# A change to a kernel

A Trainium2 kernel in Tile for eight cores. Each change is traced through the code before it is run; then its result is given, and at the end why.

## The inputs

From the reference program:

~~~python
D_MODEL = 1024
BATCH = 1
SEQ = 256
DEPTH = 1
D_RNN = 1024
RNN_BLOCKS = 16
RNN_BW = D_RNN // RNN_BLOCKS
CONV_W = 4
LRU_C = 8.0
N_HEADS = 8
HEAD_DIM = 128
D_ATT = N_HEADS * HEAD_DIM
KV_RANK = 256
IDX_HEADS = 8
IDX_DIM = 64
TOPK_MAX = 256
Q_BLOCK = 128
N_BUCKETS = 32
MAX_DIST = 128
N_EXPERTS = 16
N_GROUPS = 4
EXPERTS_PER_GROUP = N_EXPERTS // N_GROUPS
TOP_K_EXPERTS = 2
D_EXPERT = 512
ALPHA = (2 * DEPTH) ** 0.25
BETA = (8 * DEPTH) ** -0.25
LN_EPS = 1e-5
RMS_EPS = 1e-6
SPLITS = (D_RNN, D_RNN, D_ATT, KV_RANK, IDX_HEADS * IDX_DIM, IDX_DIM, IDX_HEADS, D_MODEL, D_MODEL)
D_IN = sum(SPLITS)
SPLIT_AT = tuple(int(v) for v in np.cumsum(SPLITS)[:-1])
kernel_name = "hybrid_rglru_dsa_groupmoe_deepnorm"
_drawn_inputs = setup_float32
def setup_float32(seed: int = 0) -> dict:
    key = jax.random.key(0)
    ks = jax.random.split(key, 24)
    f32 = jnp.float32
    L = DEPTH
    def nrm(k, shape, scale):
        return jax.random.normal(k, shape, f32) * scale
    u = jax.random.uniform(ks[9], (L, D_RNN), f32, 0.9, 0.999)
    a0 = u ** (1.0 / LRU_C)
    lru_lambda = jnp.log(a0) - jnp.log1p(-a0)
    return {
        "x": nrm(ks[0], (BATCH, SEQ, D_MODEL), 1.0),
        "w_in": nrm(ks[1], (L, D_MODEL, D_IN), D_MODEL ** -0.5),
        "conv_w": nrm(ks[2], (L, CONV_W, D_RNN), CONV_W ** -0.5),
        "conv_b": nrm(ks[3], (L, D_RNN), 0.01),
        "lru_wa": nrm(ks[4], (L, RNN_BLOCKS, RNN_BW, RNN_BW), RNN_BW ** -0.5),
        "lru_ba": nrm(ks[5], (L, D_RNN), 0.01),
        "lru_wx": nrm(ks[6], (L, RNN_BLOCKS, RNN_BW, RNN_BW), RNN_BW ** -0.5),
        "lru_bx": nrm(ks[7], (L, D_RNN), 0.01),
        "lru_lambda": lru_lambda,
        "kv_norm": 1.0 + nrm(ks[8], (L, KV_RANK), 0.02),
        "w_uk": nrm(ks[10], (L, N_HEADS, KV_RANK, HEAD_DIM), KV_RANK ** -0.5),
        "w_uv": nrm(ks[11], (L, N_HEADS, KV_RANK, HEAD_DIM), KV_RANK ** -0.5),
        "proj_rnn": nrm(ks[12], (L, D_RNN, D_MODEL), D_RNN ** -0.5),
        "proj_att": nrm(ks[13], (L, D_ATT, D_MODEL), D_ATT ** -0.5),
        "w_out": nrm(ks[14], (L, D_MODEL, D_MODEL), BETA * D_MODEL ** -0.5),
        "ln1_g": 1.0 + nrm(ks[15], (L, D_MODEL), 0.02),
        "ln1_b": nrm(ks[16], (L, D_MODEL), 0.01),
        "w_router": nrm(ks[17], (D_MODEL, N_EXPERTS), D_MODEL ** -0.5),
        "router_bias": nrm(ks[18], (N_EXPERTS,), 0.01),
        "exp_w_gate": nrm(ks[19], (L, N_EXPERTS, D_MODEL, D_EXPERT), D_MODEL ** -0.5),
        "exp_w_up": nrm(ks[20], (L, N_EXPERTS, D_MODEL, D_EXPERT), D_MODEL ** -0.5),
        "exp_w_down": nrm(ks[21], (L, N_EXPERTS, D_EXPERT, D_MODEL), BETA * D_EXPERT ** -0.5),
        "ln2_g": 1.0 + nrm(ks[22], (L, D_MODEL), 0.02),
        "ln2_b": nrm(ks[23], (L, D_MODEL), 0.01),
        "rel_bias": nrm(jax.random.fold_in(key, 99), (N_BUCKETS, N_HEADS), 0.1),
    }
def setup_float32(seed=0):
    import zlib
    import numpy as np
    out = dict(_drawn_inputs(seed))
    spreads = {}
    factors = {'conv_b': 11.475,
     'lru_ba': 192.604,
     'lru_bx': 64.0,
     'kv_norm': 8.0,
     'ln2_g': 22.71,
     'ln2_b': 46.606,
     'rel_bias': 4.384,
     'ln1_b': 3.211}
    for name, (base, spread) in spreads.items():
        noise = np.random.default_rng([zlib.crc32(name.encode()), seed]).standard_normal(out[name].shape)
        drawn = base * np.exp(spread * noise) if base else spread * noise
        out[name] = __import__('jax').numpy.asarray(drawn.astype(out[name].dtype))
    for name, factor in factors.items():
        out[name] = (out[name] * factor).astype(out[name].dtype)
    return out
def setup_inputs():
    return {k: jnp.asarray(v).astype(jnp.bfloat16) for k, v in setup_float32(0).items()}
~~~

## The kernel

This version passes the check below. Parts that the changes do not touch are left out, as marked.

~~~python
import math
import ml_dtypes
import numpy as np
import concourse.bass as bass
from concourse import mybir
BF = mybir.dt.bfloat16
F16 = mybir.dt.float16
F32 = mybir.dt.float32
A = mybir.ActivationFunctionType
Op = mybir.AluOpType
G8 = [list(range(8))]
ALPHA = 2.0 ** 0.25
NEG = -1.0e30
IMM = -3.0e38
O_XR, O_GR, O_Q, O_CKV, O_QI, O_KI, O_WI, O_GA, O_GB = 0, 1024, 2048, 3072, 3328, 3840, 3904, 3912, 4936
ALLC = ("core_a", "core_b", "hbm")
def input_shard_spec():
    return {
        "conv_w": (None, None, ALLC), "conv_b": (None, ALLC),
        "lru_wa": (None, ALLC, None, None), "lru_wx": (None, ALLC, None, None),
        "lru_ba": (None, ALLC), "lru_bx": (None, ALLC), "lru_lambda": (None, ALLC),
        "w_uk": (None, ALLC, None, None), "w_uv": (None, ALLC, None, None),
        "proj_rnn": (None, None, ALLC), "proj_att": (None, None, ALLC),
        "w_out": (None, ALLC, None), "rel_bias": (None, ALLC),
        "exp_w_gate": (None, ALLC, None, None), "exp_w_up": (None, ALLC, None, None),
        "exp_w_down": (None, ALLC, None, None),
    }
def _buckets():
    d = np.arange(256)
    large = 16 + (np.log(np.maximum(d, 1).astype(np.float32) / np.float32(16))
                  / np.float32(math.log(8.0)) * np.float32(16)).astype(np.int32)
    return np.where(d < 16, d, np.minimum(large, 31))
# ... lines 33 to 67 left out
def kernel(tc, ins, outs):
    nc = tc.nc
    SP = nc.sync
    def after(inst, on):
        tc.add_manual_dep(inst.ins, on.ins.name,
                          mybir.DependencyInfo(mybir.DependencyClass.NoSync, mybir.DependencyReason.DATA))
    class Ordered:
        def __init__(self, eng):
            self.eng, self.last = eng, None
        def __getattr__(self, name):
            fn = getattr(self.eng, name)
            def call(*a, **k):
                r = fn(*a, **k)
                if self.last is not None:
                    after(r, self.last)
                self.last = r
                return r
            return call
    V, S, P, T = Ordered(nc.vector), Ordered(nc.scalar), Ordered(nc.gpsimd), Ordered(nc.tensor)
# ... lines 87 to 93 left out
    d_skew = nc.dram_tensor("d_skew", [128 * 512], BF)
    def gate(inst, on):
        tc.add_manual_dep(inst.ins, on.ins.name,
                          mybir.DependencyInfo(mybir.DependencyClass.Sync, mybir.DependencyReason.DATA))
    with tc.sbuf_pool(name="sb", bufs=1) as sb, tc.psum_pool(name="ps", bufs=7) as psp, \
            tc.psum_pool(name="psw", bufs=1) as psw:
        def bank(shape, dt=F32):
            return psp.tile(shape, dt, name="bank", tag="bank")
        _n = [0]
        def st(shape, dt, name=None):
            _n[0] += 1
            return sb.tile(shape, dt, name=name or f"t{_n[0]}", tag=name or f"t{_n[0]}")
        qx = st([64, 8, 32], F32, "qx")
        mk = st([128, 2, 256], BF, "mk")
        yra = st([128, 8, 256], F16, "yra")
# ... lines 109 to 114 left out
        xs = st([128, 2, 1024], BF, "xs")
        idb = st([128, 128], BF, "idb")
        w_q64 = st([128, 8, 64], BF, "w_q64")
        w_kw = st([128, 8, 72], BF, "w_kw")
        junk = st([128, 4], F32, "junk")
        win = ins["w_in"][0].rearrange("(k p) n -> p k n", p=128)
        SP.dma_start(out=xs[:, 0], in_=ins["x"][0, 0:128, :])
        S.dma_start(out=xs[:, 1], in_=ins["x"][0, 128:256, :])
        P.memset(junk[:], 1.0)
        P.memset(idb[:], 0.0)
        P.affine_select(out=idb[:], in_=idb[:], compare_op=Op.not_equal, fill=1.0, base=0, pattern=[[-1, 128]],
                        channel_multiplier=1)
        pid = SP.partition_id()
        pidv = nc.vector.partition_id()
        c0 = st([128, 416], BF, "c0")
        S.dma_start(out=c0[:], in_=d_c0[:, :])
        oh = st([33, 512], BF, "oh")
        S.dma_start(out=oh[:], in_=d_oh[:, :])
        rel = st([33, 1], BF, "rel")
        P.memset(rel[:], NEG)
        P.dma_start(out=rel[0:32, :], in_=ins["rel_bias"][:, :])
        SP.dma_start(out=w_q64[:], in_=win[:, :, bass.ds(pid * 64 + O_QI, 64)])
        SP.dma_start(out=w_kw[:], in_=win[:, :, O_KI:O_KI + 72])
        prm = st([10, 128], BF, "prm")
        P.dma_start(out=prm[0:4, :], in_=ins["conv_w"][0])
        P.dma_start(out=prm[4:5, :], in_=ins["conv_b"][:, :])
        P.dma_start(out=prm[5:6, :], in_=ins["lru_ba"][:, :])
        P.dma_start(out=prm[6:7, :], in_=ins["lru_bx"][:, :])
        P.dma_start(out=prm[7:8, :], in_=ins["lru_lambda"][:, :])
        P.dma_start(out=prm[8:10, :], in_=ins["kv_norm"][0].rearrange("(a b) -> a b", a=2))
        w_xr = st([128, 8, 128], BF, "w_xr")
        SP.dma_start(out=w_xr[:], in_=win[:, :, bass.ds(pid * 128 + O_XR, 128)])
        cau = st([32, 256], F32, "cau")
        SP.dma_start(out=cau[:], in_=d_cau[bass.ds(pid, 1)].rearrange("o p f -> (o p) f"))
        wab = st([128, 2, 64], BF, "wab")
# ... lines 150 to 155 left out
        hm8, i4, dqs = c0[64:72, 0:256], c0[:, 256:288], c0[0:4, 288:416]
        selt, ltri, ones16, iota = c16[:, 0:64], c16[:, 64:192], c16[:, 192:320], c16[:, 320:576]
        with tc.collective(replica_groups=G8, sems=12, shared_outs=[
                qx[:], mk[:], yra[:], yaa[:], rs1[:], x1a[:], cwa[:], rs2[:], fin[:]]) as cc:
            sems = list(cc.sems)
            def send(k, dst, src, **kw):
                return cc.remote_dma_broadcast_einops(dst, src, remote_sem=sems[k], **kw)
            wz = st([128, 512], BF, "wz")
            V.memset(wz[:], 0.0)
            warm = psw.tile([128, 512], F32, name="warm", tag="warm")
            def keep(n, w=512):
                for _ in range(n):
                    T.matmul(warm[:, 0:w], wz[:, 0:128], wz[:, 0:w], start=True, stop=True)
# ... lines 169 to 173 left out
            P.tensor_copy(idf[:], idb[:])
            xT = st([128, 8, 256], BF, "xT")
            for t in range(2):
                pt = bank([128, 8, 128], BF)
                for k in range(8):
                    T.transpose(pt[:, k], xs[:, t, k * 128:(k + 1) * 128], idb[:])
                V.tensor_copy(xT[:, 0:5, t * 128:(t + 1) * 128], pt[:, 0:5])
                S.copy(xT[:, 5:8, t * 128:(t + 1) * 128], pt[:, 5:8])
            def colmm(w, m=128):
                pb = bank([128, 256])
                for k in range(8):
                    T.matmul(pb[0:m], w[:, k], xT[:, k], start=(k == 0), stop=(k == 7))
                return pb
# ... lines 187 to 189 left out
            i0 = send(0, qx[:], qi[:].rearrange("p s t j -> p s (t j)"), rearrange="R p (S o) n -> S p (R o) n")
            cc.wait_inc(sems[0], i0, acquire=[qx[:]])
            pk = colmm(w_kw, 72)
            ki = st([64, 256], F32, "ki")
# ... lines 194 to 204 left out
            V.tensor_copy(wv[64:72], pk[64:72].rearrange("p (t s j) -> p t s j", t=2, s=8)[:, :, bass.ds(pidv, 1), :])
            pv = st([128, 10], F32, "pv")
            V.tensor_copy(pv[:], pp[:])
            bv = st([128, 512], BF, "bv")
            V.tensor_copy(bv[:], pbv[:])
            S.activation(out=sp4[:, 0:1], in_=pv[:, 7:8], func=A.Softplus, scale=-1.0)
            pw = bank([128, 2, 32])
            for t in range(2):
                T.matmul(pw[:, t], hm32[64:72, t * 128:(t + 1) * 128], wv[64:72].rearrange("p t o j -> p (t o j)"),
                         start=True, stop=True)
            wsel = st([128, 2, 32], F32, "wsel")
            V.scalar_tensor_tensor(out=wsel[:], in0=pw[:], scalar=0.125 * 8.0 ** -0.5,
                                   in1=i4.unsqueeze(1).to_broadcast([128, 2, 32]), op0=Op.mult, op1=Op.mult)
            def wload(name, off, n):
                w = st([128, 8, n], BF, name)
                return w, SP.dma_start(out=w[:], in_=win[:, :, bass.ds(pid * n + off, n)])
            w_ckv = st([128, 8, 256], BF, "w_ckv")
            gate(SP.dma_start(out=w_ckv[:], in_=win[:, :, O_CKV:O_CKV + 256]), g_x0)
            gate(SP.dma_start(out=wuk[:], in_=ins["w_uk"][0, 0].rearrange("(k p) d -> p k d", p=128)), g_x0)
            gate(SP.dma_start(out=wuv[:], in_=ins["w_uv"][0, 0].rearrange("(k p) d -> p k d", p=128)), g_x0)
            w_gr, ld = wload("w_gr", O_GR, 128)
            gate(ld, g_x0)
            ld = SP.dma_start(out=d_skew[:].rearrange("(p f) -> p f", p=128), in_=bv[:])
            gate(ld, g_x0)
            w_q, ld = wload("w_q", O_Q, 128)
            gate(ld, g_x0)
            bs = st([128, 2, 256], BF, "bs")
            sk = d_skew[0:128 * 511].rearrange("(p f) -> p f", p=128)
            for t in range(2):
                SP.dma_start(out=bs[:, t], in_=sk[:, 255 - 128 * t:511 - 128 * t])
            w_ga, ld = wload("w_ga", O_GA, 128)
            gate(ld, g_x0)
            w_gb, ld = wload("w_gb", O_GB, 128)
            gate(ld, g_x0)
            own = st([128, 64], BF, "own")
# ... lines 240 to 250 left out
            for i, k in enumerate(("ln1_g", "ln1_b")):
                gate(SP.dma_start(out=lnp_c[i * 8:(i + 1) * 8, :], in_=ins[k][0].rearrange("(a b) -> a b", a=8)), g_x0)
            gate(SP.dma_start(out=p_r[:], in_=ins["proj_rnn"][0].rearrange("(p k) n -> p k n", p=128)), g_x0)
            rl = st([128, 2, 256], F32, "rl")
            for t in range(2):
                psc = bank([128, 256])
                T.matmul(psc[:], qx[:, 4 * t:4 * t + 4].rearrange("p a b -> p (a b)"), ki[:], start=True, stop=True)
                if t == 0:
                    S.activation(out=rl[:, t], in_=psc[:], func=A.Relu)
                else:
                    V.tensor_scalar(out=rl[:, t], in0=psc[:], scalar1=0.0, scalar2=None, op0=Op.max)
            S.activation(out=sp4[:, 3:4], in_=sp4[:, 0:1], func=A.Tanh)
            P.tensor_scalar(out=sp4[:, 1:2], in0=sp4[:, 0:1], scalar1=4.0, scalar2=None, op0=Op.mult)
            P.tensor_scalar(out=sp4[:, 2:3], in0=sp4[:, 0:1], scalar1=-4.0, scalar2=None, op0=Op.mult)
            pss = bank([32, 256])
            for t in range(2):
                T.matmul(pss[:], wsel[:, t], rl[:, t], start=(t == 0), stop=(t == 1))
            sc = st([32, 256], F32, "sc")
            V.tensor_tensor(out=sc[:], in0=pss[:], in1=cau[:], op=Op.add)
            hb = st([128, 2], F32, "hb")
            dg = st([128, 4, 128], F16, "dg")
            side = [lambda: V.tensor_scalar(out=hb[:], in0=pv[:, 5:7], scalar1=0.5, scalar2=None, op0=Op.mult)]
            side += [lambda k=k: V.tensor_scalar(out=dg[:, k], in0=idh[:], scalar1=pv[:, k:k + 1], scalar2=None, op0=Op.mult)
                     for k in range(4)]
            for r in range(8):
                m8 = st([32, 8], F32, f"m8_{r % 2}")
                V.max(out=m8[:], in_=sc[:])
                if side:
                    side.pop()()
                V.match_replace(out=sc[:], in_to_replace=m8[:], in_values=sc[:], imm_value=IMM)
            msk = st([32, 256], BF, "msk")
            g_mk = V.tensor_scalar(out=msk[:], in0=sc[:], scalar1=IMM, scalar2=NEG, op0=Op.not_equal, op1=Op.mult)
            inc = 0
            for t in range(2):
                inc += send(1, mk[:, t], msk[t * 16:t * 16 + 16, :], repeat="R j f -> S (R j) f")
            cc.wait_inc(sems[1], inc, acquire=[mk[:]])
            gate(SP.dma_start(out=p_a[:], in_=ins["proj_att"][0].rearrange("(p k) n -> p k n", p=128)), g_mk)
            gate(SP.dma_start(out=w_o[:], in_=ins["w_out"][0]), g_mk)
# ... lines 289 to 293 left out
            wd = st([128, 2, 4, 1024], BF, "wd")
            def chunk(which, e, h, on):
                d, nm_, n = {"g": (wg, "exp_w_gate", 8), "u": (wu, "exp_w_up", 8), "d": (wd, "exp_w_down", 4)}[which]
                src = ins[nm_][0, e].rearrange("(k p) n -> p k n", p=128)
                gate(SP.dma_start(out=d[:, e, h * n // 2:(h + 1) * n // 2], in_=src[:, h * n // 2:(h + 1) * n // 2]), on)
            chunk("g", 0, 0, g_mk)
            mh = st([128, 2], F32, "mh")
            P.memset(mh[:], -0.5)
            wkg = st([128, 2, 128], F32, "wkg")
            wvg = st([128, 2, 128], F32, "wvg")
            for w, src in ((wkg, wuk), (wvg, wuv)):
                P.tensor_tensor(out=w[:], in0=src[:], in1=pv[:, 8:10].unsqueeze(2).to_broadcast([128, 2, 128]), op=Op.mult)
            pxr = colmm(w_xr)
            xpd = st([128, 259], F16, "xpd")
            P.memset(xpd[:, 0:3], 0.0)
            S.copy(xpd[:, 3:259], pxr[:])
            csq = st([128, 256], F32, "csq")
            ssq = st([128, 2], F32, "ssq")
            pcs = []
            def ckv_half(t):
                pc = bank([128, 256])
                for k in range(8):
                    T.matmul(pc[:], xT[:, k, t * 128:(t + 1) * 128], w_ckv[:, k], start=(k == 0), stop=(k == 7))
                pcs.append(pc)
            ckv_half(0)
            pcv = bank([128, 256])
            for k in range(4):
                T.matmul(pcv[:], dg[:, k], xpd[:, k:k + 256], start=(k == 0), stop=(k == 3))
            S.activation(out=csq[:], in_=pcs[0][:], func=A.Square, scale=0.0625, accum_out=ssq[:, 0:1])
            xr = st([128, 256], F16, "xr")
            S.activation(out=xr[:], in_=pcv[:], func=A.Identity, bias=pv[:, 4:5])
            ckv_half(1)
            S.activation(out=csq[:], in_=pcs[1][:], func=A.Square, scale=0.0625, accum_out=ssq[:, 1:2])
            rst = st([128, 2], F32, "rst")
            P.tensor_scalar(out=rst[:], in0=ssq[:], scalar1=1e-6, scalar2=None, op0=Op.add)
            P.tensor_tensor(out=rst[:], in0=rst[:], in1=mh[:], op=Op.pow)
            pga = bank([128, 2, 256])
            for i in range(2):
                for b in range(2):
                    T.matmul(pga[b * 64:(b + 1) * 64, i], wab[b * 64:(b + 1) * 64, i], xr[b * 64:(b + 1) * 64, :],
                             start=True, stop=True, tile_position=(b * 64, b * 64))
            tr = st([128, 2, 256], F32, "tr")
            for i in range(2):
                S.activation(out=tr[:, i], in_=pga[:, i], func=A.Tanh, scale=0.5, bias=hb[:, i:i + 1])
            th = st([128, 256], F32, "th")
            S.activation(out=th[:], in_=tr[:, 0], func=A.Tanh, scale=sp4[:, 1:2], bias=sp4[:, 1:2])
            aa = st([128, 256], F32, "aa")
            S.activation(out=aa[:], in_=tr[:, 0], func=A.Exp, scale=sp4[:, 2:3], bias=sp4[:, 2:3])
            vv = st([128, 256], F32, "vv")
            S.activation(out=vv[:], in_=aa[:], func=A.Square)
            pgr = colmm(w_gr)
            P.tensor_scalar(out=vv[:], in0=vv[:], scalar1=1.0, scalar2=None, op0=Op.add)
            P.tensor_tensor(out=vv[:], in0=vv[:], in1=th[:], op=Op.mult)
            ckn = st([128, 2, 256], F32, "ckn")
            pct = bank([128, 2, 256])
            for t in range(2):
# ... lines 350 to 355 left out
            S.activation(out=g2[:], in_=pgr[:], func=A.Square, scale=0.044715 ** 0.5)
            P.tensor_scalar(out=g2[:], in0=g2[:], scalar1=1.0, scalar2=None, op0=Op.add)
            P.tensor_tensor(out=g2[:], in0=g2[:], in1=g1[:], op=Op.mult)
            ckT = st([128, 2, 256], F32, "ckT")
            S.copy(ckT[:], pct[:])
            pkk = bank([128, 256])
            for h in range(2):
                T.matmul(pkk[:], wkg[:, h], ckT[:, h], start=(h == 0), stop=(h == 1))
            pq = colmm(w_q)
            kvk = st([128, 256], F32, "kvk")
            S.copy(kvk[:], pkk[:])
            qT = st([128, 256], F32, "qT")
            S.activation(out=qT[:], in_=pq[:], func=A.Copy, scale=128.0 ** -0.5)
            S.activation(out=g2[:], in_=g2[:], func=A.Tanh, scale=0.7978845608028654)
            S.activation(out=vv[:], in_=vv[:], func=A.Sqrt, scale=0.0625)
            plg = [bank([128, 256]), bank([128, 256])]
            for t in range(2):
                T.matmul(plg[t][:], qT[:, t * 128:(t + 1) * 128], kvk[:], start=True, stop=False)
                T.matmul(plg[t][:], idb[:], bs[:, t], start=False, stop=False)
            kvu = st([128, 2, 128], F16, "kvu")
            pku = bank([128, 2, 128])
            for t in range(2):
                for h in range(2):
                    T.matmul(pku[:, t], ckT[:, h, t * 128:(t + 1) * 128], wvg[:, h], start=(h == 0), stop=(h == 1))
            pga2 = colmm(w_ga)
            pgb2 = colmm(w_gb)
            tga = st([128, 256], F32, "tga")
            tgb = st([128, 256], F32, "tgb")
            S.activation(out=tga[:], in_=pga2[:], func=A.Tanh, scale=0.5)
            S.copy(kvu[:], pku[:])
            uu = st([128, 256], F32, "uu")
            gate(P.tensor_tensor(out=vv[:], in0=vv[:], in1=xr[:], op=Op.mult), g_mk)
            V.scalar_tensor_tensor(out=uu[:], in0=tr[:, 1], scalar=1.0, in1=vv[:], op0=Op.add, op1=Op.mult)
            hh = st([128, 256], F32, "hh")
            V.tensor_tensor_scan(out=hh[:], data0=aa[:], data1=uu[:], initial=0.0, op0=Op.mult, op1=Op.add)
            P.tensor_scalar(out=g2[:], in0=g2[:], scalar1=1.0, scalar2=None, op0=Op.add)
            P.tensor_tensor(out=g2[:], in0=g2[:], in1=g1[:], op=Op.mult)
            yr = st([128, 256], F16, "yr")
            P.tensor_tensor(out=yr[:], in0=hh[:], in1=g2[:], op=Op.mult)
            i2 = send(2, yra[:], yr[:], repeat="R (pp k) f -> S (R pp) k f", sizes={"k": 8})
            cc.wait_inc(sems[2], i2, acquire=[yra[:]])
            gs = st([32, 12], F32, "gs")
            P.memset(gs[:], NEG)
            mgr = st([32, 8], F32, "mgr")
            P.memset(mgr[:], 2.0e37)
            mer = st([32, 8], F32, "mer")
            P.memset(mer[:], 2.0e37)
            epsc = st([128, 2], F32, "epsc")
            P.memset(epsc[:, 0:1], 1e-5)
            P.memset(epsc[:, 1:2], 0.5)
            on32 = st([128, 2, 32], F32, "on32")
            P.memset(on32[:, 0], -1.0)
            P.memset(on32[:, 1], 1.0)
            nm = st([128, 2], F32, "nm")
            pe = st([128, 2, 256], F16, "pe")
            sm = st([128, 2], F32, "sm")
# ... lines 412 to 420 left out
                V.tensor_reduce(out=nm[:, t:t + 1], in_=plg[t][:], op=Op.max, axis=mybir.AxisListType.X, negate=True)
                S.activation(out=pe[:, t], in_=plg[t][:], func=A.Exp, bias=nm[:, t:t + 1],
                             accum_out=sm[:, t:t + 1])
            for t in range(2):
                V.reciprocal(rsm[:, t:t + 1], sm[:, t:t + 1])
                V.tensor_scalar(out=pn[:, t], in0=pe[:, t], scalar1=rsm[:, t:t + 1], scalar2=None, op0=Op.mult)
                for k in range(2):
# ... lines 428 to 432 left out
            i3 = send(3, yaa[:], ya[:], repeat="R (pp k) f -> S (R pp) k f", sizes={"k": 8})
            cc.wait_inc(sems[3], i3, acquire=[yaa[:]])
            chunk("u", 0, 0, g_ya)
            chunk("g", 0, 1, g_ya)
            S.activation(out=tgb[:], in_=pgb2[:], func=A.Tanh, scale=0.5)
            S.activation(out=junk[:, 0:1], in_=pe[:, 1, 0:1], func=A.Sqrt, scale=0.0)
            ppr = bank([128, 256])
            for k in range(8):
                T.matmul(ppr[:], p_r[:, k], yra[:, k], start=(k == 0), stop=(k == 7))
            mr = st([128, 256], F16, "mr")
# ... lines 443 to 446 left out
                for h in range(2):
                    pms[t, h] = bank([128, 512])
                    T.matmul(pms[t, h][:], mr[:, t * 128:(t + 1) * 128], w_o[:, h * 512:(h + 1) * 512], start=True, stop=False)
            wrg = st([128, 8, 16], F32, "wrg")
            wrb = st([128, 8, 16], F32, "wrb")
            ppa = bank([128, 256])
            for k in range(8):
                T.matmul(ppa[:], p_a[:, k], yaa[:, k], start=(k == 0), stop=(k == 7))
# ... lines 455 to 460 left out
            for t in range(2):
# ... lines 462 to 467 left out
                i4_ = send(4 + t, rs1[:, t], mx[:, t], rearrange="R (S j) f -> S (R j) f")
                cc.wait_inc(sems[4 + t], i4_, acquire=[rs1[:, t]])
            chunk("u", 0, 1, g_mx[1])
            chunk("g", 1, 0, g_mx[1])
# ... lines 472 to 476 left out
                             xs[:, t, dq * 256:(dq + 1) * 256], start=(t == 0), stop=(t == 1),
                             tile_position=(0, dq * 32))
            S.activation(out=xo[:], in_=pxo[:], func=A.Copy, scale=ALPHA)
            plc = bank([128, 16], BF)
            T.transpose(plc[:], lnp_c[:], idb[0:16, 0:16])
            gcol = st([128, 16], F32, "gcol")
            S.copy(gcol[:], plc[:])
            P.tensor_tensor(out=wrg[:], in0=w_rt[:], in1=gcol[:, 0:8].unsqueeze(2).to_broadcast([128, 8, 16]), op=Op.mult)
            P.tensor_tensor(out=wrb[:], in0=w_rt[:], in1=gcol[:, 8:16].unsqueeze(2).to_broadcast([128, 8, 16]), op=Op.mult)
            rb2 = st([32, 16], F32, "rb2")
            P.tensor_scalar(out=rb2[:], in0=rb[:], scalar1=2.0, scalar2=None, op0=Op.mult)
            lnB = st([128, 4, 256], F32, "lnB")
            for i in range(2):
                plp = bank([128, 512])
                T.matmul(plp[:], dqs, lnp[:, 2 * i:2 * i + 2].rearrange("p a b -> p (a b)"), start=True, stop=True)
                S.copy(lnB[:, 2 * i:2 * i + 2].rearrange("p a b -> p (a b)"), plp[:])
            pzt = bank([128, 2, 128])
            def rs_sum(rs):
                pz = bank([128, 256])
                for t in range(2):
                    for dq in range(4):
                        T.matmul(pz[dq * 32:(dq + 1) * 32, :], selt[:, t * 32:(t + 1) * 32],
                                 rs[:, t, dq * 256:(dq + 1) * 256], start=(t == 0), stop=(t == 1),
                                 tile_position=(0, dq * 32), skip_group_check=True)
                return pz
            def ln_stats(pz, resid, name):
                z = st([128, 256], F32, name + "z")
                ss = st([128, 2], F32, name + "ss")
# ... lines 505 to 513 left out
                return z, pst, gz
            def ln_finish(z, pst, gi, out_dt, name):
                mv = st([128, 4], F32, name + "mv")
                V.tensor_copy(mv[:, 0:2], pst[:])
                V.scalar_tensor_tensor(out=mv[:, 2:3], in0=mv[:, 0:1], scalar=mv[:, 0:1], in1=mv[:, 1:2],
                                       op0=Op.mult, op1=Op.subtract)
                S.activation(out=mv[:, 3:4], in_=mv[:, 2:3], func=A.Sqrt, scale=-1.0, bias=epsc[:, 0:1])
                zg = st([128, 256], F32, name + "zg")
                V.scalar_tensor_tensor(out=zg[:], in0=z[:], scalar=mv[:, 0:1], in1=lnB[:, gi],
                                       op0=Op.subtract, op1=Op.mult)
                V.reciprocal(mv[:, 3:4], mv[:, 3:4])
                o = st([128, 256], out_dt, name + "o")
                V.scalar_tensor_tensor(out=o[:], in0=zg[:], scalar=mv[:, 3:4], in1=lnB[:, gi + 1],
                                       op0=Op.mult, op1=Op.add)
                return o, mv
# ... lines 529 to 535 left out
                for h in range(2):
                    T.matmul(prt[:], zT[:, h, dq * 32:(dq + 1) * 32], wrg[:, dq * 2 + h],
                             start=(dq == 0 and h == 0), stop=(dq == 3 and h == 1))
            pgw = bank([32, 2, 16])
            for i, w in enumerate((wrg, wrb)):
                for k in range(8):
                    T.matmul(pgw[:, i], on32[:, i], w[:, k], start=(k == 0), stop=(k == 7))
            gwn = st([32, 2, 16], F32, "gwn")
            x1, mv1 = ln_finish(z1, pst1, 0, F16, "l1")
            S.copy(gwn[:], pgw[:])
            S.activation(out=junk[:, 1:2], in_=mv1[:, 3:4], func=A.Silu, scale=0.0)
            keep(8)
            inc = 0
            for dq in range(4):
                for t in range(2):
                    inc += send(6, x1a[:, t, dq * 256:(dq + 1) * 256], x1[dq * 32 + t * 16:dq * 32 + t * 16 + 16, :],
                                repeat="R j f -> S (R j) f")
            cc.wait_inc(sems[6], inc, acquire=[x1a[:]])
            lg = st([32, 16], F32, "lg")
            V.scalar_tensor_tensor(out=lg[:], in0=gwn[:, 0], scalar=mv1[0:32, 0:1], in1=prt[:], op0=Op.mult, op1=Op.add)
# ... lines 556 to 588 left out
            for t in range(2):
                inc += send(7, cwa[:, t].unsqueeze(1),
                            cb[t * 16:t * 16 + 16, :].rearrange("p (s e) -> p s e", s=8),
                            rearrange="R j (S o) e -> S (R j) o e")
            cc.wait_inc(sems[7], inc, acquire=[cwa[:]])
            chunk("u", 1, 1, g_cb)
            for e in range(2):
# ... lines 596 to 609 left out
            ysum = st([128, 2, 1024], F16, "ysum")
            def moe_pass(s0, first):
                pm = st([128, 2, 2, 64], F16, "pm")
                pmw = st([128, 2, 2, 64], F16, "pmw")
# ... lines 614 to 679 left out
        for hf in range(2):
# ... lines 681 to 683 left out
~~~

## The check

Each version is built for the chip and then run in the instruction-level simulator with its race detector on. The run must end, and the outputs must be finite and agree with the reference within bounds. A version can fail by a data race, a semaphore race, a deadlock, NaN or inf, wrong values, a read of memory that it has not written, or a refusal by the build. The simulator fills memory that was never written with NaN and refuses most reads of bytes that still belong to an earlier tile. Tile gives a tile its slot at its first write; tiles of one tag take their slots in the order in which the code first writes them, while other ready work may be reordered; a deadlock over slots is found when the kernel is built.

## Change 1, to the kernel above

~~~diff
--- before.py
+++ after.py
@@ -142,8 +142,8 @@
         P.dma_start(out=prm[6:7, :], in_=ins["lru_bx"][:, :])
         P.dma_start(out=prm[7:8, :], in_=ins["lru_lambda"][:, :])
         P.dma_start(out=prm[8:10, :], in_=ins["kv_norm"][0].rearrange("(a b) -> a b", a=2))
-        w_xr = st([128, 8, 128], BF, "w_xr")
-        SP.dma_start(out=w_xr[:], in_=win[:, :, bass.ds(pid * 128 + O_XR, 128)])
+        w_ckv = st([128, 8, 256], BF, "w_ckv")
+        SP.dma_start(out=w_ckv[:], in_=win[:, :, O_CKV:O_CKV + 256])
         cau = st([32, 256], F32, "cau")
         SP.dma_start(out=cau[:], in_=d_cau[bass.ds(pid, 1)].rearrange("o p f -> (o p) f"))
         wab = st([128, 2, 64], BF, "wab")
@@ -174,11 +174,11 @@
             P.tensor_copy(idf[:], idb[:])
             xT = st([128, 8, 256], BF, "xT")
             for t in range(2):
-                pt = bank([128, 8, 128], BF)
-                for k in range(8):
-                    T.transpose(pt[:, k], xs[:, t, k * 128:(k + 1) * 128], idb[:])
-                V.tensor_copy(xT[:, 0:5, t * 128:(t + 1) * 128], pt[:, 0:5])
-                S.copy(xT[:, 5:8, t * 128:(t + 1) * 128], pt[:, 5:8])
+                for hf in range(2):
+                    pt = bank([128, 4, 128], BF)
+                    for k in range(4):
+                        T.transpose(pt[:, k], xs[:, t, (hf * 4 + k) * 128:(hf * 4 + k + 1) * 128], idb[:])
+                    (V.tensor_copy if hf == 0 else S.copy)(xT[:, hf * 4:hf * 4 + 4, t * 128:(t + 1) * 128], pt[:])
             def colmm(w, m=128):
                 pb = bank([128, 256])
                 for k in range(8):
@@ -205,35 +205,32 @@
             V.tensor_copy(wv[64:72], pk[64:72].rearrange("p (t s j) -> p t s j", t=2, s=8)[:, :, bass.ds(pidv, 1), :])
             pv = st([128, 10], F32, "pv")
             V.tensor_copy(pv[:], pp[:])
+            dg = st([128, 4, 128], F16, "dg")
+            for k in range(4):
+                V.tensor_scalar(out=dg[:, k], in0=idh[:], scalar1=pv[:, k:k + 1], scalar2=None, op0=Op.mult)
+            hb = st([128, 2], F32, "hb")
+            V.tensor_scalar(out=hb[:], in0=pv[:, 5:7], scalar1=0.5, scalar2=None, op0=Op.mult)
+            S.activation(out=sp4[:, 0:1], in_=pv[:, 7:8], func=A.Softplus, scale=-1.0)
             bv = st([128, 512], BF, "bv")
-            V.tensor_copy(bv[:], pbv[:])
-            S.activation(out=sp4[:, 0:1], in_=pv[:, 7:8], func=A.Softplus, scale=-1.0)
-            pw = bank([128, 2, 32])
-            for t in range(2):
-                T.matmul(pw[:, t], hm32[64:72, t * 128:(t + 1) * 128], wv[64:72].rearrange("p t o j -> p (t o j)"),
-                         start=True, stop=True)
-            wsel = st([128, 2, 32], F32, "wsel")
-            V.scalar_tensor_tensor(out=wsel[:], in0=pw[:], scalar=0.125 * 8.0 ** -0.5,
-                                   in1=i4.unsqueeze(1).to_broadcast([128, 2, 32]), op0=Op.mult, op1=Op.mult)
             def wload(name, off, n):
                 w = st([128, 8, n], BF, name)
                 return w, SP.dma_start(out=w[:], in_=win[:, :, bass.ds(pid * n + off, n)])
-            w_ckv = st([128, 8, 256], BF, "w_ckv")
-            gate(SP.dma_start(out=w_ckv[:], in_=win[:, :, O_CKV:O_CKV + 256]), g_x0)
+            w_xr, ld = wload("w_xr", O_XR, 128)
+            gate(ld, g_x0)
+            w_gr, ld = wload("w_gr", O_GR, 128)
+            gate(ld, g_x0)
             gate(SP.dma_start(out=wuk[:], in_=ins["w_uk"][0, 0].rearrange("(k p) d -> p k d", p=128)), g_x0)
             gate(SP.dma_start(out=wuv[:], in_=ins["w_uv"][0, 0].rearrange("(k p) d -> p k d", p=128)), g_x0)
-            w_gr, ld = wload("w_gr", O_GR, 128)
+            w_q, ld = wload("w_q", O_Q, 128)
             gate(ld, g_x0)
             ld = SP.dma_start(out=d_skew[:].rearrange("(p f) -> p f", p=128), in_=bv[:])
             gate(ld, g_x0)
-            w_q, ld = wload("w_q", O_Q, 128)
+            w_ga, ld = wload("w_ga", O_GA, 128)
             gate(ld, g_x0)
             bs = st([128, 2, 256], BF, "bs")
             sk = d_skew[0:128 * 511].rearrange("(p f) -> p f", p=128)
             for t in range(2):
                 SP.dma_start(out=bs[:, t], in_=sk[:, 255 - 128 * t:511 - 128 * t])
-            w_ga, ld = wload("w_ga", O_GA, 128)
-            gate(ld, g_x0)
             w_gb, ld = wload("w_gb", O_GB, 128)
             gate(ld, g_x0)
             own = st([128, 64], BF, "own")
@@ -252,13 +249,20 @@
                 gate(SP.dma_start(out=lnp_c[i * 8:(i + 1) * 8, :], in_=ins[k][0].rearrange("(a b) -> a b", a=8)), g_x0)
             gate(SP.dma_start(out=p_r[:], in_=ins["proj_rnn"][0].rearrange("(p k) n -> p k n", p=128)), g_x0)
             rl = st([128, 2, 256], F32, "rl")
-            for t in range(2):
-                psc = bank([128, 256])
-                T.matmul(psc[:], qx[:, 4 * t:4 * t + 4].rearrange("p a b -> p (a b)"), ki[:], start=True, stop=True)
-                if t == 0:
-                    S.activation(out=rl[:, t], in_=psc[:], func=A.Relu)
-                else:
-                    V.tensor_scalar(out=rl[:, t], in0=psc[:], scalar1=0.0, scalar2=None, op0=Op.max)
+            psc = []
+            for t in range(2):
+                psc.append(bank([128, 256]))
+                T.matmul(psc[t][:], qx[:, 4 * t:4 * t + 4].rearrange("p a b -> p (a b)"), ki[:], start=True, stop=True)
+            pw = bank([128, 2, 32])
+            for t in range(2):
+                T.matmul(pw[:, t], hm32[64:72, t * 128:(t + 1) * 128], wv[64:72].rearrange("p t o j -> p (t o j)"),
+                         start=True, stop=True)
+            S.activation(out=rl[:, 0], in_=psc[0][:], func=A.Relu)
+            wsel = st([128, 2, 32], F32, "wsel")
+            V.scalar_tensor_tensor(out=wsel[:], in0=pw[:], scalar=0.125 * 8.0 ** -0.5,
+                                   in1=i4.unsqueeze(1).to_broadcast([128, 2, 32]), op0=Op.mult, op1=Op.mult)
+            V.tensor_scalar(out=rl[:, 1], in0=psc[1][:], scalar1=0.0, scalar2=None, op0=Op.max)
+            V.tensor_copy(bv[:], pbv[:])
             S.activation(out=sp4[:, 3:4], in_=sp4[:, 0:1], func=A.Tanh)
             P.tensor_scalar(out=sp4[:, 1:2], in0=sp4[:, 0:1], scalar1=4.0, scalar2=None, op0=Op.mult)
             P.tensor_scalar(out=sp4[:, 2:3], in0=sp4[:, 0:1], scalar1=-4.0, scalar2=None, op0=Op.mult)
@@ -267,16 +271,9 @@
                 T.matmul(pss[:], wsel[:, t], rl[:, t], start=(t == 0), stop=(t == 1))
             sc = st([32, 256], F32, "sc")
             V.tensor_tensor(out=sc[:], in0=pss[:], in1=cau[:], op=Op.add)
-            hb = st([128, 2], F32, "hb")
-            dg = st([128, 4, 128], F16, "dg")
-            side = [lambda: V.tensor_scalar(out=hb[:], in0=pv[:, 5:7], scalar1=0.5, scalar2=None, op0=Op.mult)]
-            side += [lambda k=k: V.tensor_scalar(out=dg[:, k], in0=idh[:], scalar1=pv[:, k:k + 1], scalar2=None, op0=Op.mult)
-                     for k in range(4)]
             for r in range(8):
                 m8 = st([32, 8], F32, f"m8_{r % 2}")
                 V.max(out=m8[:], in_=sc[:])
-                if side:
-                    side.pop()()
                 V.match_replace(out=sc[:], in_to_replace=m8[:], in_values=sc[:], imm_value=IMM)
             msk = st([32, 256], BF, "msk")
             g_mk = V.tensor_scalar(out=msk[:], in0=sc[:], scalar1=IMM, scalar2=NEG, op0=Op.not_equal, op1=Op.mult)
@@ -299,51 +296,42 @@
             chunk("g", 0, 0, g_mk)
             mh = st([128, 2], F32, "mh")
             P.memset(mh[:], -0.5)
+            xpd = st([128, 259], F16, "xpd")
+            P.memset(xpd[:, 0:3], 0.0)
+            epsc = st([128, 2], F32, "epsc")
+            P.memset(epsc[:, 0:1], 1e-5)
+            P.memset(epsc[:, 1:2], 0.5)
+            gs = st([32, 12], F32, "gs")
+            P.memset(gs[:], NEG)
+            mgr = st([32, 8], F32, "mgr")
+            P.memset(mgr[:], 2.0e37)
+            mer = st([32, 8], F32, "mer")
+            P.memset(mer[:], 2.0e37)
+            on32 = st([128, 2, 32], F32, "on32")
+            P.memset(on32[:, 0], -1.0)
+            P.memset(on32[:, 1], 1.0)
+            csq = st([128, 256], F32, "csq")
+            ssq = st([128, 2], F32, "ssq")
+            pcs = []
+            for t in range(2):
+                pc = bank([128, 256])
+                for k in range(8):
+                    T.matmul(pc[:], xT[:, k, t * 128:(t + 1) * 128], w_ckv[:, k], start=(k == 0), stop=(k == 7))
+                S.activation(out=csq[:], in_=pc[:], func=A.Square, scale=0.0625, accum_out=ssq[:, t:t + 1])
+                pcs.append(pc)
+            rst = st([128, 2], F32, "rst")
+            P.tensor_scalar(out=rst[:], in0=ssq[:], scalar1=1e-6, scalar2=None, op0=Op.add)
+            P.tensor_tensor(out=rst[:], in0=rst[:], in1=mh[:], op=Op.pow)
             wkg = st([128, 2, 128], F32, "wkg")
             wvg = st([128, 2, 128], F32, "wvg")
             for w, src in ((wkg, wuk), (wvg, wuv)):
                 P.tensor_tensor(out=w[:], in0=src[:], in1=pv[:, 8:10].unsqueeze(2).to_broadcast([128, 2, 128]), op=Op.mult)
             pxr = colmm(w_xr)
-            xpd = st([128, 259], F16, "xpd")
-            P.memset(xpd[:, 0:3], 0.0)
             S.copy(xpd[:, 3:259], pxr[:])
-            csq = st([128, 256], F32, "csq")
-            ssq = st([128, 2], F32, "ssq")
-            pcs = []
-            def ckv_half(t):
-                pc = bank([128, 256])
-                for k in range(8):
-                    T.matmul(pc[:], xT[:, k, t * 128:(t + 1) * 128], w_ckv[:, k], start=(k == 0), stop=(k == 7))
-                pcs.append(pc)
-            ckv_half(0)
+            pgr = colmm(w_gr)
             pcv = bank([128, 256])
             for k in range(4):
                 T.matmul(pcv[:], dg[:, k], xpd[:, k:k + 256], start=(k == 0), stop=(k == 3))
-            S.activation(out=csq[:], in_=pcs[0][:], func=A.Square, scale=0.0625, accum_out=ssq[:, 0:1])
-            xr = st([128, 256], F16, "xr")
-            S.activation(out=xr[:], in_=pcv[:], func=A.Identity, bias=pv[:, 4:5])
-            ckv_half(1)
-            S.activation(out=csq[:], in_=pcs[1][:], func=A.Square, scale=0.0625, accum_out=ssq[:, 1:2])
-            rst = st([128, 2], F32, "rst")
-            P.tensor_scalar(out=rst[:], in0=ssq[:], scalar1=1e-6, scalar2=None, op0=Op.add)
-            P.tensor_tensor(out=rst[:], in0=rst[:], in1=mh[:], op=Op.pow)
-            pga = bank([128, 2, 256])
-            for i in range(2):
-                for b in range(2):
-                    T.matmul(pga[b * 64:(b + 1) * 64, i], wab[b * 64:(b + 1) * 64, i], xr[b * 64:(b + 1) * 64, :],
-                             start=True, stop=True, tile_position=(b * 64, b * 64))
-            tr = st([128, 2, 256], F32, "tr")
-            for i in range(2):
-                S.activation(out=tr[:, i], in_=pga[:, i], func=A.Tanh, scale=0.5, bias=hb[:, i:i + 1])
-            th = st([128, 256], F32, "th")
-            S.activation(out=th[:], in_=tr[:, 0], func=A.Tanh, scale=sp4[:, 1:2], bias=sp4[:, 1:2])
-            aa = st([128, 256], F32, "aa")
-            S.activation(out=aa[:], in_=tr[:, 0], func=A.Exp, scale=sp4[:, 2:3], bias=sp4[:, 2:3])
-            vv = st([128, 256], F32, "vv")
-            S.activation(out=vv[:], in_=aa[:], func=A.Square)
-            pgr = colmm(w_gr)
-            P.tensor_scalar(out=vv[:], in0=vv[:], scalar1=1.0, scalar2=None, op0=Op.add)
-            P.tensor_tensor(out=vv[:], in0=vv[:], in1=th[:], op=Op.mult)
             ckn = st([128, 2, 256], F32, "ckn")
             pct = bank([128, 2, 256])
             for t in range(2):
@@ -356,56 +344,59 @@
             S.activation(out=g2[:], in_=pgr[:], func=A.Square, scale=0.044715 ** 0.5)
             P.tensor_scalar(out=g2[:], in0=g2[:], scalar1=1.0, scalar2=None, op0=Op.add)
             P.tensor_tensor(out=g2[:], in0=g2[:], in1=g1[:], op=Op.mult)
+            xr = st([128, 256], F16, "xr")
+            S.activation(out=xr[:], in_=pcv[:], func=A.Identity, bias=pv[:, 4:5])
             ckT = st([128, 2, 256], F32, "ckT")
             S.copy(ckT[:], pct[:])
+            pq = colmm(w_q)
+            pga = bank([128, 2, 256])
+            for i in range(2):
+                for b in range(2):
+                    T.matmul(pga[b * 64:(b + 1) * 64, i], wab[b * 64:(b + 1) * 64, i], xr[b * 64:(b + 1) * 64, :],
+                             start=True, stop=True, tile_position=(b * 64, b * 64))
+            tr = st([128, 2, 256], F32, "tr")
+            for i in range(2):
+                S.activation(out=tr[:, i], in_=pga[:, i], func=A.Tanh, scale=0.5, bias=hb[:, i:i + 1])
             pkk = bank([128, 256])
             for h in range(2):
                 T.matmul(pkk[:], wkg[:, h], ckT[:, h], start=(h == 0), stop=(h == 1))
-            pq = colmm(w_q)
-            kvk = st([128, 256], F32, "kvk")
-            S.copy(kvk[:], pkk[:])
             qT = st([128, 256], F32, "qT")
             S.activation(out=qT[:], in_=pq[:], func=A.Copy, scale=128.0 ** -0.5)
             S.activation(out=g2[:], in_=g2[:], func=A.Tanh, scale=0.7978845608028654)
-            S.activation(out=vv[:], in_=vv[:], func=A.Sqrt, scale=0.0625)
+            P.tensor_scalar(out=g2[:], in0=g2[:], scalar1=1.0, scalar2=None, op0=Op.add)
+            P.tensor_tensor(out=g2[:], in0=g2[:], in1=g1[:], op=Op.mult)
+            kvk = st([128, 256], F32, "kvk")
+            S.copy(kvk[:], pkk[:])
+            th = st([128, 256], F32, "th")
+            S.activation(out=th[:], in_=tr[:, 0], func=A.Tanh, scale=sp4[:, 1:2], bias=sp4[:, 1:2])
+            aa = st([128, 256], F32, "aa")
+            S.activation(out=aa[:], in_=tr[:, 0], func=A.Exp, scale=sp4[:, 2:3], bias=sp4[:, 2:3])
+            vv = st([128, 256], F32, "vv")
+            S.activation(out=vv[:], in_=aa[:], func=A.Square)
+            S.activation(out=junk[:, 2:3], in_=vv[:, 0:1], func=A.Sqrt, scale=0.0)
             plg = [bank([128, 256]), bank([128, 256])]
             for t in range(2):
                 T.matmul(plg[t][:], qT[:, t * 128:(t + 1) * 128], kvk[:], start=True, stop=False)
                 T.matmul(plg[t][:], idb[:], bs[:, t], start=False, stop=False)
+            V.scalar_tensor_tensor(out=vv[:], in0=vv[:], scalar=1.0, in1=th[:], op0=Op.add, op1=Op.mult)
+            uu = st([128, 256], F32, "uu")
+            V.scalar_tensor_tensor(out=uu[:], in0=tr[:, 1], scalar=1.0, in1=xr[:], op0=Op.add, op1=Op.mult)
+            S.activation(out=vv[:], in_=vv[:], func=A.Sqrt, scale=0.0625)
+            S.activation(out=junk[:, 3:4], in_=vv[:, 0:1], func=A.Exp, scale=0.0)
+            V.tensor_tensor(out=uu[:], in0=uu[:], in1=vv[:], op=Op.mult)
+            hh = st([128, 256], F32, "hh")
+            V.tensor_tensor_scan(out=hh[:], data0=aa[:], data1=uu[:], initial=0.0, op0=Op.mult, op1=Op.add)
             kvu = st([128, 2, 128], F16, "kvu")
             pku = bank([128, 2, 128])
             for t in range(2):
                 for h in range(2):
                     T.matmul(pku[:, t], ckT[:, h, t * 128:(t + 1) * 128], wvg[:, h], start=(h == 0), stop=(h == 1))
+            S.copy(kvu[:], pku[:])
             pga2 = colmm(w_ga)
             pgb2 = colmm(w_gb)
             tga = st([128, 256], F32, "tga")
             tgb = st([128, 256], F32, "tgb")
-            S.activation(out=tga[:], in_=pga2[:], func=A.Tanh, scale=0.5)
-            S.copy(kvu[:], pku[:])
-            uu = st([128, 256], F32, "uu")
-            gate(P.tensor_tensor(out=vv[:], in0=vv[:], in1=xr[:], op=Op.mult), g_mk)
-            V.scalar_tensor_tensor(out=uu[:], in0=tr[:, 1], scalar=1.0, in1=vv[:], op0=Op.add, op1=Op.mult)
-            hh = st([128, 256], F32, "hh")
-            V.tensor_tensor_scan(out=hh[:], data0=aa[:], data1=uu[:], initial=0.0, op0=Op.mult, op1=Op.add)
-            P.tensor_scalar(out=g2[:], in0=g2[:], scalar1=1.0, scalar2=None, op0=Op.add)
-            P.tensor_tensor(out=g2[:], in0=g2[:], in1=g1[:], op=Op.mult)
             yr = st([128, 256], F16, "yr")
-            P.tensor_tensor(out=yr[:], in0=hh[:], in1=g2[:], op=Op.mult)
-            i2 = send(2, yra[:], yr[:], repeat="R (pp k) f -> S (R pp) k f", sizes={"k": 8})
-            cc.wait_inc(sems[2], i2, acquire=[yra[:]])
-            gs = st([32, 12], F32, "gs")
-            P.memset(gs[:], NEG)
-            mgr = st([32, 8], F32, "mgr")
-            P.memset(mgr[:], 2.0e37)
-            mer = st([32, 8], F32, "mer")
-            P.memset(mer[:], 2.0e37)
-            epsc = st([128, 2], F32, "epsc")
-            P.memset(epsc[:, 0:1], 1e-5)
-            P.memset(epsc[:, 1:2], 0.5)
-            on32 = st([128, 2, 32], F32, "on32")
-            P.memset(on32[:, 0], -1.0)
-            P.memset(on32[:, 1], 1.0)
             nm = st([128, 2], F32, "nm")
             pe = st([128, 2, 256], F16, "pe")
             sm = st([128, 2], F32, "sm")
@@ -421,6 +412,9 @@
                 V.tensor_reduce(out=nm[:, t:t + 1], in_=plg[t][:], op=Op.max, axis=mybir.AxisListType.X, negate=True)
                 S.activation(out=pe[:, t], in_=plg[t][:], func=A.Exp, bias=nm[:, t:t + 1],
                              accum_out=sm[:, t:t + 1])
+            V.tensor_tensor(out=yr[:], in0=hh[:], in1=g2[:], op=Op.mult)
+            i2 = send(2, yra[:], yr[:], repeat="R (pp k) f -> S (R pp) k f", sizes={"k": 8})
+            cc.wait_inc(sems[2], i2, acquire=[yra[:]])
             for t in range(2):
                 V.reciprocal(rsm[:, t:t + 1], sm[:, t:t + 1])
                 V.tensor_scalar(out=pn[:, t], in0=pe[:, t], scalar1=rsm[:, t:t + 1], scalar2=None, op0=Op.mult)
@@ -434,8 +428,19 @@
             cc.wait_inc(sems[3], i3, acquire=[yaa[:]])
             chunk("u", 0, 0, g_ya)
             chunk("g", 0, 1, g_ya)
+            S.activation(out=tga[:], in_=pga2[:], func=A.Tanh, scale=0.5)
             S.activation(out=tgb[:], in_=pgb2[:], func=A.Tanh, scale=0.5)
             S.activation(out=junk[:, 0:1], in_=pe[:, 1, 0:1], func=A.Sqrt, scale=0.0)
+            wrg = st([128, 8, 16], F32, "wrg")
+            wrb = st([128, 8, 16], F32, "wrb")
+            plc = bank([128, 16], BF)
+            T.transpose(plc[:], lnp_c[:], idb[0:16, 0:16])
+            gcol = st([128, 16], F32, "gcol")
+            S.copy(gcol[:], plc[:])
+            P.tensor_tensor(out=wrg[:], in0=w_rt[:], in1=gcol[:, 0:8].unsqueeze(2).to_broadcast([128, 8, 16]), op=Op.mult)
+            P.tensor_tensor(out=wrb[:], in0=w_rt[:], in1=gcol[:, 8:16].unsqueeze(2).to_broadcast([128, 8, 16]), op=Op.mult)
+            rb2 = st([32, 16], F32, "rb2")
+            P.tensor_scalar(out=rb2[:], in0=rb[:], scalar1=2.0, scalar2=None, op0=Op.mult)
             ppr = bank([128, 256])
             for k in range(8):
                 T.matmul(ppr[:], p_r[:, k], yra[:, k], start=(k == 0), stop=(k == 7))
@@ -447,8 +452,6 @@
                 for h in range(2):
                     pms[t, h] = bank([128, 512])
                     T.matmul(pms[t, h][:], mr[:, t * 128:(t + 1) * 128], w_o[:, h * 512:(h + 1) * 512], start=True, stop=False)
-            wrg = st([128, 8, 16], F32, "wrg")
-            wrb = st([128, 8, 16], F32, "wrb")
             ppa = bank([128, 256])
             for k in range(8):
                 T.matmul(ppa[:], p_a[:, k], yaa[:, k], start=(k == 0), stop=(k == 7))
@@ -477,14 +480,12 @@
                              xs[:, t, dq * 256:(dq + 1) * 256], start=(t == 0), stop=(t == 1),
                              tile_position=(0, dq * 32))
             S.activation(out=xo[:], in_=pxo[:], func=A.Copy, scale=ALPHA)
-            plc = bank([128, 16], BF)
-            T.transpose(plc[:], lnp_c[:], idb[0:16, 0:16])
-            gcol = st([128, 16], F32, "gcol")
-            S.copy(gcol[:], plc[:])
-            P.tensor_tensor(out=wrg[:], in0=w_rt[:], in1=gcol[:, 0:8].unsqueeze(2).to_broadcast([128, 8, 16]), op=Op.mult)
-            P.tensor_tensor(out=wrb[:], in0=w_rt[:], in1=gcol[:, 8:16].unsqueeze(2).to_broadcast([128, 8, 16]), op=Op.mult)
-            rb2 = st([32, 16], F32, "rb2")
-            P.tensor_scalar(out=rb2[:], in0=rb[:], scalar1=2.0, scalar2=None, op0=Op.mult)
+            pgw = bank([32, 2, 16])
+            for i, w in enumerate((wrg, wrb)):
+                for k in range(8):
+                    T.matmul(pgw[:, i], on32[:, i], w[:, k], start=(k == 0), stop=(k == 7))
+            gwn = st([32, 2, 16], F32, "gwn")
+            S.copy(gwn[:], pgw[:])
             lnB = st([128, 4, 256], F32, "lnB")
             for i in range(2):
                 plp = bank([128, 512])
@@ -536,15 +537,9 @@
                 for h in range(2):
                     T.matmul(prt[:], zT[:, h, dq * 32:(dq + 1) * 32], wrg[:, dq * 2 + h],
                              start=(dq == 0 and h == 0), stop=(dq == 3 and h == 1))
-            pgw = bank([32, 2, 16])
-            for i, w in enumerate((wrg, wrb)):
-                for k in range(8):
-                    T.matmul(pgw[:, i], on32[:, i], w[:, k], start=(k == 0), stop=(k == 7))
-            gwn = st([32, 2, 16], F32, "gwn")
             x1, mv1 = ln_finish(z1, pst1, 0, F16, "l1")
-            S.copy(gwn[:], pgw[:])
             S.activation(out=junk[:, 1:2], in_=mv1[:, 3:4], func=A.Silu, scale=0.0)
-            keep(8)
+            keep(14)
             inc = 0
             for dq in range(4):
                 for t in range(2):
~~~

### Trace

1. The diff, hunk by hunk.
 - Early load: `w_xr` [128,8,128] is replaced by `w_ckv` [128,8,256] on the SP queue, ungated.
 - Transposes: two `pt` banks of [128,8,128] BF become four of [128,4,128] BF; the copies to `xT` split by `hf`.
 - After `pv`: `dg`, `hb` and the Softplus move up. `V.tensor_copy(bv[:], pbv[:])`, `pw` and `wsel` leave this place. The loads are reordered around `w_xr`, `w_gr`, `w_q`, `w_ga`, with the `d_skew` store and the `bs` loads among them.
 - Scores: `psc` becomes a list; `pw`, `wsel` and the copy into `bv` come back here.
 - Top-k loop: the `side` work is removed.
 - Middle: the memsets of `xpd`, `epsc`, `gs`, `mgr`, `mer`, `on32` move up; the ckv halves become one loop; `pgr` moves up.
 - Recurrence: `xr`, `pga`, `pq`, `pkk`, `g2`, `vv`, `uu` and `hh` are reordered; two table-warming writes go to `junk[:, 2:3]` and `junk[:, 3:4]`; `yr` moves to V, with send 2 after the exponentials.
 - Tail: `tga` moves after send 3; `plc`, `gcol`, `wrg`, `wrb`, `rb2`, `pgw`, `gwn` move up; `keep(8)` becomes `keep(14)`.

2. Early load. `w_ckv` now has one write, `SP.dma_start(out=w_ckv[:], ...)`, and its first reader is `T.matmul(pc[:], xT[:, k, ...], w_ckv[:, k], ...)`. `w_xr` is now made by `wload("w_xr", O_XR, 128)`, which also writes it before `colmm(w_xr)`. Each name is allocated exactly once, since the later `w_ckv = st(...)` is removed. Both weights keep their readers supplied.

3. Transposes. For t=0, hf=0, the slices run from 0 to 511 and land in `xT[:, 0:4, 0:128]`, copied by V. For hf=1 they run from 512 to 1023 and land in `xT[:, 4:8, 0:128]`, copied by S. For t=1, hf=1, the target is `xT[:, 4:8, 128:256]`. The four trips cover all 8 × 256 columns. One `pt` is 4·128·2 = 1024 bytes, within a 2 KiB bank, and the four tiles fit in seven slots. Indices and bank size agree.

4. `dg` and `hb`. Is everything they read written earlier? `pv` is written by `V.tensor_copy(pv[:], pp[:])` just above. `idh` is made in a left-out line; the lines that could hold it before this place are 169 to 173 and 194 to 204, so its writer is not visible. `hb` reads `pv[:, 5:7]`, already copied. The readers are `T.matmul(pcv[:], dg[:, k], ...)` and the Tanh with `bias=hb[:, i:i + 1]`, both later. `hb` and the `pv` half of `dg` are covered; `idh` rests on an unseen line and is not used for the verdict.

5. `bv`. The new text in order is:
 `bv = st([128, 512], BF, "bv")`,
 then the `w_xr`, `w_gr`, `wuk`, `wuv`, `w_q` loads,
 then `ld = SP.dma_start(out=d_skew[:].rearrange("(p f) -> p f", p=128), in_=bv[:])`,
 then `SP.dma_start(out=bs[:, t], in_=sk[:, ...])` for t = 0 and 1,
 and only in the next hunk, after `V.tensor_scalar(out=rl[:, 1], ...)`, the line `V.tensor_copy(bv[:], pbv[:])`.
 Who writes `bv` before the DMA reads it? `bv` is a new tile of its own tag, and every line between its `st` call and the DMA is printed; none names it as an output. Left-out lines before this place cannot write this tile, as it does not yet exist.

6. Could Tile still place the copy first? Dependencies come from the access history as instructions are traced. When the DMA is traced, `bv` has no writer, so no read-after-write edge is made. When the copy is traced, the DMA is already a reader, so the edge made is write-after-read: the copy waits for the DMA. The gate does not help, because `gate(ld, g_x0)` ties the DMA to `g_x0`, a handle from the earlier left-out lines, already in use by the loads above; it is not the later copy. The required order is therefore inverted, not merely loose.

7. What follows from it. The store reads all 128 × 512 bf16 of `bv`, 1024 bytes per partition, never written. Moreover a tile gets its slot at its first write, and here the first write comes after a read of it, so the DMA names a tile with no contents. If execution went on, `d_skew` would carry those bytes into `bs`, and `T.matmul(plg[t][:], idb[:], bs[:, t], start=False, stop=False)` would add them to the logits: NaN in a memory filled with NaN. The NaN is a consequence; the read itself is met first, whether at the build or in the run.

8. Scores. `psc[0]`, `psc[1]`, `pw` and `pss` follow `pbv` in the bank tag. V reads `pw` for `wsel`, then `psc[1]`, then `pbv`. S reads `psc[0]`. No reader waits for a bank seven places later: the seven tiles after `pbv`, taking it as the tile just before `psc[0]`, are `psc[0]`, `psc[1]`, `pw`, `pss`, both `pc` and `pxr`, and the `pbv` copy depends on none of the last four. No slot cycle appears here.

9. Middle banks. `pc` ×2, `pxr`, `pgr`, `pcv`, `pct`, `pq` are seven, and `pga` is the eighth. `pga` needs one of them freed: `pxr` is freed by `S.copy(xpd[:, 3:259], pxr[:])`, which precedes even `pcv`. `pga` itself needs `xr`, from `pcv`, on S before `ckT`. That order closes without a cycle.

10. Recurrence algebra. The old form was (tr1 + 1) · (sqrt · xr); the new one is `uu` = (tr1 + 1) · xr, then `uu` · `vv` after the Sqrt. `vv` is (aa² + 1) · th in both. The V operand forms are SBUF tensors with F32 or F16 types, which VectorE accepts. The values agree up to rounding. The writes to `junk[:, 2:3]` and `junk[:, 3:4]` lie within [128,4] and their inputs are written.

11. Tail. `tga` and `tgb` keep `pga2` and `pgb2` live through the attention banks of lines 412 to 432, which are left out, so that count cannot be formed; both readers depend only on T work already issued. `plc` reads `lnp_c`, loaded by the printed gated DMAs. `wrg` and `wrb` are written before `pgw` reads them. `on32` is set by the moved memsets. `keep(14)` only repeats writes to `warm`. These moves keep their writers ahead of their readers.

12. Weighing. The slot questions in steps 8 and 9 close on printed lines. The read in step 5 holds on every schedule, since the only write of `bv` is ordered after it. It is ahead of the NaN logits of step 7, and ahead of any numeric comparison. The forecast is a failure by a read of memory never written, with NaN as the less likely label for the same fault.

Verdict before the run: it reads memory that it has not written, or goes out of bounds (chance of passing: 3 in 100).

### Result

The version read memory that it had not written, or went out of bounds.

~~~text
concourse.bass_interp.WorkerFailure: Worker process crashed during simulation: 1 (exit code 1), 2 (exit code 1), 3 (exit code 1), 4 (exit code 1), 5 (exit code 1), 6 (exit code 1), 7 (exit code 1), 8 (exit code 1)
Worker 1 raised RuntimeError: Attempt to read data for sbuf tensor bv_241 (id: 44) accessed memory that's uninitialized
(The other workers' errors are in this exception's `raised`, and on stderr.)
~~~

## Trying a fix

Step 5 found this: `bv_241` is the tile `bv`, read by the `d_skew` store before `V.tensor_copy(bv[:], pbv[:])` is traced. A repair has to put that write ahead of the store; moving it directly under `bv = st(...)` leaves the new load order whole.

~~~diff
--- before.py
+++ after.py
@@ -213,4 +213,5 @@
             S.activation(out=sp4[:, 0:1], in_=pv[:, 7:8], func=A.Softplus, scale=-1.0)
             bv = st([128, 512], BF, "bv")
+            V.tensor_copy(bv[:], pbv[:])
             def wload(name, off, n):
                 w = st([128, 8, n], BF, name)
@@ -263,5 +264,4 @@
                                    in1=i4.unsqueeze(1).to_broadcast([128, 2, 32]), op0=Op.mult, op1=Op.mult)
             V.tensor_scalar(out=rl[:, 1], in0=psc[1][:], scalar1=0.0, scalar2=None, op0=Op.max)
-            V.tensor_copy(bv[:], pbv[:])
             S.activation(out=sp4[:, 3:4], in_=sp4[:, 0:1], func=A.Tanh)
             P.tensor_scalar(out=sp4[:, 1:2], in0=sp4[:, 0:1], scalar1=4.0, scalar2=None, op0=Op.mult)
~~~

With the copy traced first, the store gains a read-after-write wait on V, and the `bs` loads follow the filled `d_skew`. No tile or byte is added, and `pbv` is released earlier, so bank pressure does not grow. The remaining risk is a second fault that the crash hid, in the reordered recurrence or in moved readers of tiles written in left-out lines, such as `w_rt`, `rb` and `idh`. A pass is the likelier outcome. Chance of passing: 84 in 100.

The patched version passed the check.

The pass confirms that the read of unwritten `bv` is gone and no second fault showed; it was not run on a chip. The patch cures the fault: the store now depends on the copy. It gives up one part of the change, the copy delayed until after V's score work. Moving the store and the `bs` loads below the copy could keep that. The forecast's remark on writers of `w_rt`, `rb` and `idh` guessed at left-out lines.

## Why change 1 failed

Dependencies come from the access history in traced order, by the language's dependency tracking: a read traced before the only write gets no wait for it, and the write can only be made to wait for the read. Before the change the copy stood directly after `bv = st([128, 512], BF, "bv")`, ahead of the store. A chip would be harmed too (not run): by the code, stale bytes go through `d_skew` and `bs` into the attention logits.

The trace in hindsight. The forecast was right, by the right cause. Steps 5 and 6 decided it. Step 7 left open "whether at the build or in the run"; the message settles it as the run, in simulation.

Step 9's seven banks with `pga` eighth agree with the printed lines (350 to 355 are left out). Step 8's seven tiles after `pbv` rest on "taking it as the tile just before", a guess at left-out lines; `idh` in step 4 and the bank count in step 11 rest on left-out lines too. A deadlock over slots is found at the build, and the failing version was built, so its bank order holds none; the patched version keeps that order and only copies out `pbv` earlier. Step 11's last sentence also rests on the writers of `w_rt` and `rb`, which are not printed. The patched version's pass settles the doubt about `idh`, `w_rt` and `rb`.

Three sentences of the trace are too strong, though the verdict rests on none of them. Step 4's list of lines that could hold the writer of `idh` is too short, since other left-out lines, such as 187 to 189, also come before that place. Step 11 says that the readers of `pga2` and `pgb2` "depend only on T work already issued", but `S` is an `Ordered` engine, so both also follow every earlier `S` instruction, the attention exponentials included; and of lines 412 to 432 it calls left out, 421 to 427 are printed. Step 12 says that the slot questions "close on printed lines", which step 8's guess about `pbv` does not allow.

To carry over. When a change moves a tile's only write in Tile code, check that every read of it, including a DMA store left behind among reordered loads, still comes later in the code; a gate on another instruction does not replace that.
